# A change to a kernel

A Trainium2 kernel in Tile. Each change is traced through the code before it is run; then its result is given, and at the end why.

## The inputs

From the reference program:

~~~python
D_MODEL = 1024
BATCH = 1
SEQ = 256
DEPTH = 2
CTX_LEN = 256
GRID_W = 64
MLA_HEADS = 8
MLA_NOPE = 64
MLA_ROPE = 32
MLA_V = 64
MLA_QK = MLA_NOPE + MLA_ROPE
Q_LORA = 768
KV_LORA = 256
NA_HEADS = 8
NA_DIM = 64
NA_KH = 8
NA_KW = 16
D_FF = 4 * D_MODEL
N_BRANCH = 2
ROPE_BASE = 10000.0
ROPE_PAIRS = MLA_ROPE // 4
EPS = 1e-6
Q_BLOCK = 128
OFF_CQ = N_BRANCH * D_MODEL
OFF_CKV = OFF_CQ + Q_LORA
OFF_KR = OFF_CKV + KV_LORA
OFF_NA = OFF_KR + MLA_ROPE
IN_COLS = OFF_NA + 3 * NA_HEADS * NA_DIM
kernel_name = "hybrid_mla_natten_dit_trunk"
_drawn_inputs = setup_inputs
def setup_inputs(seed: int = 0) -> dict:
    key = jax.random.key(seed)
    ks = jax.random.split(key, 24)
    L = DEPTH
    gain = lambda k, n: 1.0 + _normal(k, (L, n), 0.1)
    return {
        "x": _normal(ks[0], (BATCH, SEQ, D_MODEL), 1.0),
        "c": _normal(ks[1], (BATCH, D_MODEL), 1.0),
        "ctx": _normal(ks[2], (BATCH, CTX_LEN, D_MODEL), 1.0),
        "c_ctx": _normal(ks[3], (D_MODEL,), 1.0),
        "w_ada": _normal(ks[4], (L, D_MODEL, 6 * D_MODEL), D_MODEL ** -0.5),
        "b_ada": _normal(ks[5], (L, 6 * D_MODEL), 0.02),
        "g_attn": gain(ks[6], D_MODEL),
        "w_in": _normal(ks[7], (L, D_MODEL, IN_COLS), D_MODEL ** -0.5),
        "g_qa": gain(ks[8], Q_LORA),
        "w_uq": _normal(ks[9], (L, Q_LORA, MLA_HEADS * MLA_QK), Q_LORA ** -0.5),
        "g_kva": gain(ks[10], KV_LORA),
        "w_ukv": _normal(ks[11], (L, KV_LORA, MLA_HEADS * (MLA_NOPE + MLA_V)), KV_LORA ** -0.5),
        "g_mla_q": gain(ks[12], MLA_QK),
        "g_mla_k": gain(ks[13], MLA_QK),
        "g_na_q": gain(ks[14], NA_DIM),
        "g_na_k": gain(ks[15], NA_DIM),
        "rpb": _normal(ks[16], (L, NA_HEADS, 2 * NA_KH - 1, 2 * NA_KW - 1), 0.1),
        "w_mla_o": _normal(ks[17], (L, MLA_HEADS * MLA_V, D_MODEL), (MLA_HEADS * MLA_V) ** -0.5),
        "w_na_o": _normal(ks[18], (L, NA_HEADS * NA_DIM, D_MODEL), (NA_HEADS * NA_DIM) ** -0.5),
        "w_out": _normal(ks[19], (L, D_MODEL, D_MODEL), D_MODEL ** -0.5),
        "g_mlp": gain(ks[20], D_MODEL),
        "w_ff1": _normal(ks[21], (L, D_MODEL, D_FF), D_MODEL ** -0.5),
        "w_ff2": _normal(ks[22], (L, D_FF, D_MODEL), D_FF ** -0.5),
    }
def setup_inputs(seed=0):
    import zlib
    import numpy as np
    out = dict(_drawn_inputs(seed))
    spreads = {}
    factors = {'g_attn': 3.37,
     'g_qa': 8.0,
     'g_kva': 3.461,
     'g_mla_q': 8.0,
     'g_mla_k': 8.0,
     'g_na_q': 8.0,
     'g_na_k': 8.0,
     'rpb': 8.0}
    for name, (base, spread) in spreads.items():
        noise = np.random.default_rng([zlib.crc32(name.encode()), seed]).standard_normal(out[name].shape)
        drawn = base * np.exp(spread * noise) if base else spread * noise
        out[name] = __import__('jax').numpy.asarray(drawn.astype(out[name].dtype))
    for name, factor in factors.items():
        out[name] = (out[name] * factor).astype(out[name].dtype)
    return out
~~~

## The kernel

This version passes the check below.

~~~python
from contextlib import ExitStack
import concourse.bass as bass
import concourse.tile as tile
from concourse import mybir
from concourse._compat import with_exitstack
F32 = mybir.dt.float32
F32R = mybir.dt.float32r
AF = mybir.ActivationFunctionType
ALU = mybir.AluOpType
AX = mybir.AxisListType.X
D = 1024
KD = 8
DEPTH = 2
LC = 256
LX = 256
TT = LC + LX
GW = 64
ROWS = LX // GW
NH = 8
NOPE = 64
RD = 32
HD = 64
QK = NOPE + RD
QL = 768
KVL = 256
DFF = 4096
OFF_CQ = 2 * D
OFF_CKV = OFF_CQ + QL
OFF_KR = OFF_CKV + KVL
OFF_NA = OFF_KR + RD
RW = 31
RPB = 15 * RW
EPS = 1e-6
NRAW, NHL, NTMP = 5, 3, 5
NG0 = 6
NSP = (3, 3, 3)
QSC = float(QK) ** -0.5
NSC = float(HD) ** -0.5
@with_exitstack
def trunk(ctx: ExitStack, tc, t):
    nc = tc.nc
    PSUM = bass.MemoryType.PSUM
    const = ctx.enter_context(tc.tile_pool(name="const", bufs=1))
    wp = ctx.enter_context(tc.tile_pool(name="w", bufs=1))
    act = ctx.enter_context(tc.tile_pool(name="act", bufs=1))
    sp = ctx.enter_context(tc.tile_pool(name="sp", bufs=1))
    pp = ctx.enter_context(tc.tile_pool(name="pp", bufs=1, space=PSUM))
    BANKS = {"A": 3, "B": 2, "C": 2, "D": 1}
    def ps(tag):
        return pp.tile([128, 512], F32, tag="ps" + tag, name="ps" + tag, bufs=BANKS[tag])
    cyc = [0]
    def psx():
        cyc[0] += 1
        return ps("ABACBAC"[cyc[0] % 7])
    ident = const.tile([128, 128], F32, name="ident")
    nc.sync.dma_start(out=ident, in_=t["ident"])
    rev = const.tile([128, 128], F32, name="rev")
    wmask = const.tile([128, GW], F32, name="wmask")
    ropec = const.tile([128, 2, 2, RD], F32, name="ropec")
    ropeq = const.tile([128, DEPTH, 2, 2, RD], F32, name="ropeq")
    gqr = const.tile([128, DEPTH, RD], F32, name="gqr")
    gkr = const.tile([128, DEPTH, RD], F32, name="gkr")
    gcm = const.tile([QK, DEPTH], F32, name="gcm")
    gcn = const.tile([128, DEPTH], F32, name="gcn")
    def bc(ap2d):
        return bass.AP(tensor=ap2d.tensor, offset=ap2d.offset, ap=[[0, 128]] + list(ap2d.ap))
    ones = const.tile([128, 4], F32, name="ones")
    nc.vector.memset(ones[:, 0:1], 1.0 / D)
    nc.vector.memset(ones[:, 1:2], 1.0 / QL)
    nc.vector.memset(ones[:, 2:3], 1.0 / KVL)
    nc.vector.memset(ones[:, 3:4], 1.0)
    mhalf = const.tile([128, 1], F32, name="mhalf")
    nc.vector.memset(mhalf, -0.5)
    NPR = 48 + 8 + 8 + 6 + 2
    prow = [const.tile([NPR, 128], F32, name=f"prow{l}") for l in range(DEPTH)]
    crow = const.tile([16, 128], F32, name="crow")
    pT = const.tile([128, DEPTH, NPR], F32, name="pT")
    cT = const.tile([128, 16], F32, name="cT")
    xT_d = tc.dram_tile([128, KD, TT], F32, name="xT_d")
    g_d = tc.dram_tile([128, 16, TT], F32, name="g_d")
    def mm3(out, sh, sl, mh, ml, first, last):
        nc.tensor.matmul(out, sh, mh, start=first, stop=False)
        nc.tensor.matmul(out, sh, ml, start=False, stop=False)
        nc.tensor.matmul(out, sl, mh, start=False, stop=last)
    def raw_tile():
        return wp.tile([128, 1024], F32, tag="raw", name="raw", bufs=NRAW)
    def hl_tile():
        hi = wp.tile([128, 1024], F32R, tag="whi", name="whi", bufs=NHL)
        lo = wp.tile([128, 1024], F32R, tag="wlo", name="wlo", bufs=NHL)
        return hi, lo
    def v3(tl, k, n):
        return tl[:, : k * n].rearrange("p (k n) -> p k n", k=k)
    def wraw(w, k0, kc, c0, cols, alt=None):
        raw = v3(alt() if alt else raw_tile(), kc, cols)
        nc.sync.dma_start(
            out=raw,
            in_=w[k0 * 128:(k0 + kc) * 128, c0:c0 + cols].rearrange("(k p) f -> p k f", p=128),
        )
        return raw
    def wsplit(src, k, n):
        hi, lo = hl_tile()
        hi, lo = v3(hi, k, n), v3(lo, k, n)
        nc.scalar.activation(out=hi, in_=src, func=AF.Copy)
        nc.vector.tensor_tensor(out=lo, in0=src, in1=hi.bitcast(F32), op=ALU.subtract)
        return hi, lo
    def proj_a(w, k0, kc, f0, nf, moves, cols, evac, bank=None):
        mh, ml = moves
        N = cols.stop - cols.start
        per = 8 // kc
        for f in range(0, nf, per):
            raw = wraw(w, k0, kc, (f0 + f) * 128, per * 128)
            h, lo = wsplit(raw, kc, per * 128)
            for j in range(per):
                fs = slice(j * 128, (j + 1) * 128)
                o = (ps(bank[(f + j) % len(bank)]) if bank else psx())[:, :N]
                for k in range(kc):
                    mm3(o, h[:, k, fs], lo[:, k, fs], mh(k)[:, cols], ml(k)[:, cols], k == 0, k == kc - 1)
                evac(f + j, o)
                flush()
                if side:
                    next(side[0], None)
    side = []
    def rsqrt(dst, src):
        n = 1
        for d in src.shape[1:]:
            n *= d
        e = mhalf[:, 0:1].to_broadcast([128, n])
        return nc.gpsimd.tensor_tensor(out=dst, in0=src, in1=e, op=ALU.pow)
    silu = const.tile([128, KD, 32], F32, name="silu")
    modT = [const.tile([128, 48, 2], F32, name=f"modT{l}") for l in range(DEPTH)]
    A1 = [const.tile([128, KD, 2], F32, name=f"A1_{l}") for l in range(DEPTH)]
    A2 = [const.tile([128, KD, 2], F32, name=f"A2_{l}") for l in range(DEPTH)]
    G1 = [const.tile([128, KD, 2], F32, name=f"G1_{l}") for l in range(DEPTH)]
    def mod_use(l, j, f, n, m):
        if j in (1, 4):
            go = 48 if j == 1 else 56
            A = (A1 if j == 1 else A2)[l]
            nc.vector.scalar_tensor_tensor(
                out=A[:, f:f + n, :], in0=m, scalar=1.0,
                in1=pT[:, l, go + f:go + f + n].unsqueeze(2).to_broadcast([128, n, 2]),
                op0=ALU.add, op1=ALU.mult)
        if j == 2:
            nc.vector.tensor_scalar(out=G1[l][:, f:f + n, :], in0=m, scalar1=0.5, scalar2=None, op0=ALU.mult)
    def ada_unit(l, j, f, bank="C", alt=None, defer=False):
        c0 = j * 8 + f
        o = ps(bank)
        for r in range(2):
            raw = wraw(t["w_ada"][l], r * 4, 4, c0 * 128, 256, alt)
            for g in range(4):
                k = r * 4 + g
                nc.tensor.matmul(
                    o[32 * g:32 * g + 32, :256], silu[:, k], raw[:, g],
                    start=(r == 0), stop=(r == 1),
                    tile_position=(0, 32 * g),
                )
        s = sp.tile([128, 256], F32, tag="ada", name="ada", bufs=2)
        nc.scalar.activation(out=s, in_=o[:, :256], func=AF.Copy)
        def second():
            o2 = ps(bank)
            for b in range(2):
                nc.tensor.transpose(o2[:, b * 128:(b + 1) * 128], s[:, b * 128:(b + 1) * 128], ident)
            m = modT[l][:, c0:c0 + 2, :]
            nc.vector.tensor_reduce(
                out=m, in_=o2[:, :256].rearrange("p (b g z) -> p b z g", b=2, g=4)[:, :, 0:2, :],
                op=ALU.add, axis=AX,
            )
            nc.vector.tensor_tensor(
                out=m, in0=m, in1=pT[:, l, c0:c0 + 2].unsqueeze(2).to_broadcast([128, 2, 2]), op=ALU.add)
            mod_use(l, j, f, 2, m)
        if not defer:
            return second()
        ada_late.append(second)
    ada_late = []
    def ada_side(l, parts, acc):
        for j in parts:
            a = acc()
            for k in range(KD):
                raw = wraw(t["w_ada"][l], k, 1, j * D, D)[:, 0]
                for z in range(2):
                    sc = silu[:, k, z:z + 1]
                    if k == 0:
                        nc.vector.tensor_scalar(out=a[:, z], in0=raw, scalar1=sc, scalar2=None, op0=ALU.mult)
                    else:
                        nc.vector.scalar_tensor_tensor(out=a[:, z], in0=raw, scalar=sc, in1=a[:, z],
                                                       op0=ALU.mult, op1=ALU.add)
                yield
            o = ps("C")
            for g in range(4):
                nc.tensor.matmul(o[32 * g:32 * g + 32, :], ones[:, 3:4].to_broadcast([128, 32]),
                                 a[:, g // 2, g % 2 * 512:g % 2 * 512 + 512], start=True, stop=True,
                                 tile_position=(0, 32 * g))
            s = sp.tile([128, TT], F32, tag="tmp", name="ada", bufs=NTMP)
            nc.scalar.activation(out=s, in_=o, func=AF.Copy)
            yield
            o = ps("C")
            for b in range(4):
                nc.tensor.transpose(o[:, b * 128:(b + 1) * 128], s[:, b * 128:(b + 1) * 128], ident)
            m = modT[l][:, j * 8:j * 8 + 8, :]
            o = o.rearrange("p (b z h i) -> p z h b i", b=4, z=2, h=2)[:, :, :, :, 0]
            for z in range(2):
                nc.vector.tensor_tensor(out=m[:, :, z].rearrange("p (h b) -> p h b", h=2), in0=o[:, z],
                                        in1=pT[:, l, j * 8:j * 8 + 8].rearrange("p (h b) -> p h b", h=2), op=ALU.add)
            mod_use(l, j, 0, 8, m)
            yield
    def r_tok(acc, T, col):
        nt = T // 128
        o = ps("D")
        for i in range(nt):
            nc.tensor.matmul(o[:, i:i + 1], acc[:, i * 128:(i + 1) * 128], ones[:, col:col + 1],
                             start=True, stop=True)
        ms = sp.tile([128, 4], F32, tag="ms", name="ms", bufs=2)
        nc.vector.tensor_scalar(out=ms[:, :nt], in0=o[:, :nt], scalar1=EPS, scalar2=None, op0=ALU.add)
        r = sp.tile([128, 4], F32, tag="rt", name="rt", bufs=4)
        rsqrt(r[:, :nt], ms[:, :nt])
        return r
    def r_bcast(r, T):
        o = ps("D")
        for i in range(T // 128):
            nc.tensor.matmul(o[:, i * 128:(i + 1) * 128], r[:, i:i + 1].to_broadcast([128, 128]), ident,
                             start=True, stop=True)
        return o
    def sumsq(xT, T):
        acc = sp.tile([128, TT], F32, tag="acc", name="acc", bufs=2)
        for k in range(KD):
            sq = sp.tile([128, TT], F32, tag="tmp", name="sq", bufs=NTMP)
            if k == 0:
                nc.scalar.activation(out=acc[:, :T], in_=xT[:, k, :], func=AF.Square)
            else:
                nc.scalar.activation(out=sq[:, :T], in_=xT[:, k, :], func=AF.Square)
                nc.vector.tensor_tensor(out=acc[:, :T], in0=acc[:, :T], in1=sq[:, :T], op=ALU.add)
        return acc
    def norm_apply(k, xT, R, A, SH, hh, hl, streams):
        T = streams[-1][1].stop
        u = sp.tile([128, TT], F32, tag="tmp", name="u", bufs=NTMP)
        for s, c in streams:
            nc.vector.scalar_tensor_tensor(out=u[:, c], in0=xT[:, k, c], scalar=A[:, k, s:s + 1],
                                           in1=R[:, c], op0=ALU.mult, op1=ALU.mult)
        for s, c in streams:
            nc.scalar.activation(out=hh[:, k, c], in_=u[:, c], func=AF.Identity, bias=SH[:, k, s:s + 1])
        for s, c in streams:
            nc.vector.scalar_tensor_tensor(out=hl[:, k, c], in0=u[:, c], scalar=SH[:, k, s:s + 1],
                                           in1=hh[:, k, c].bitcast(F32), op0=ALU.add, op1=ALU.subtract)
    def atile(tag, T=TT, dt=F32R, n=8):
        a = act.tile([128, 4096], dt, tag=tag, name=tag, bufs=2 if tag in "hG" else 1)
        return a[:, :n * T].rearrange("p (k n) -> p k n", k=n)
    def load_rows(l, eng):
        o = 0
        for src, n in ((t["b_ada"][l], 48), (t["g_attn"][l], 8), (t["g_mlp"][l], 8), (t["g_qa"][l], 6),
                       (t["g_kva"][l], 2)):
            eng.dma_start(out=prow[l][o:o + n, :], in_=src.rearrange("(r q) -> r q", q=128))
            o += n
    def rows_t(l):
        o = ps("D")
        nc.tensor.transpose(o[:, :NPR], prow[l], ident[:NPR, :NPR])
        nc.vector.tensor_copy(pT[:, l, :], o[:, :NPR])
    warm = const.tile([128, 1], F32, name="warm")
    nc.scalar.activation(out=warm, in_=mhalf, func=AF.Exp)
    nc.sync.dma_start(out=crow[0:8, :], in_=t["c"][0].rearrange("(r q) -> r q", q=128))
    nc.sync.dma_start(out=crow[8:16, :], in_=t["c_ctx"].rearrange("(r q) -> r q", q=128))
    pre_ctx = ExitStack()
    xpool = pre_ctx.enter_context(tc.tile_pool(name="pre", bufs=1))
    xT = xpool.tile([128, KD, TT], F32, name="xT")
    gcm2 = xpool.tile([NOPE, DEPTH], F32, name="gcm2")
    gcn2 = xpool.tile([128, DEPTH], F32, name="gcn2")
    xrow = act.tile([128, 4096], F32, tag="G", name="xrow", bufs=2).rearrange("p (i d) -> p i d", i=4)
    for i in range(4):
        src = t["ctx"] if i < 2 else t["x"]
        nc.gpsimd.dma_start(out=xrow[:, i], in_=src[0, (i % 2) * 128:(i % 2 + 1) * 128, :])
    load_rows(0, nc.scalar)
    o = ps("D")
    nc.tensor.transpose(o[:, :16], crow, ident[:16, :16])
    nc.vector.tensor_copy(cT, o[:, :16])
    nc.vector.memset(silu, 0.0)
    e = const.tile([128, 16], F32, name="e")
    nc.scalar.activation(out=e, in_=cT, func=AF.Exp, scale=-1.0)
    nc.vector.tensor_scalar(out=e, in0=e, scalar1=1.0, scalar2=None, op0=ALU.add)
    nc.vector.reciprocal(out=e, in_=e)
    for z in range(2):
        cs = slice(8 - 8 * z, 16 - 8 * z)
        nc.vector.tensor_tensor(out=silu[:, :, z], in0=cT[:, cs], in1=e[:, cs], op=ALU.mult)
    rows_t(0)
    def late_consts():
        dma = nc.gpsimd.dma_start
        dma(out=gqr, in_=bc(t["g_mla_q"][:, NOPE:QK]))
        dma(out=gkr, in_=bc(t["g_mla_k"][:, NOPE:QK]))
        dma(out=ropec, in_=t["rope"])
        dma(out=gcm[0:NOPE, :], in_=t["g_mla_q"][:, 0:NOPE].rearrange("l d -> d l"))
        dma(out=gcm2, in_=t["g_mla_k"][:, 0:NOPE].rearrange("l d -> d l"))
        for z in (0, HD):
            dma(out=gcn[z:z + HD, :], in_=t["g_na_q"].rearrange("l d -> d l"))
            dma(out=gcn2[z:z + HD, :], in_=t["g_na_k"].rearrange("l d -> d l"))
        dma(out=rev, in_=t["rev"])
        dma(out=wmask, in_=t["wmask"])
        load_rows(1, nc.gpsimd)
        keep, v = tc.keep_in_program_order, nc.vector
        keep(v.memset(gcm[NOPE:QK, :], 1.0))
        keep(v.tensor_scalar(out=gqr, in0=gqr, scalar1=QSC, scalar2=None, op0=ALU.mult))
        keep(v.scalar_tensor_tensor(out=gcm[0:NOPE], in0=gcm[0:NOPE], scalar=QSC, in1=gcm2, op0=ALU.mult, op1=ALU.mult))
        keep(v.scalar_tensor_tensor(out=gcn, in0=gcn, scalar=NSC, in1=gcn2, op0=ALU.mult, op1=ALU.mult))
        for l in range(DEPTH):
            keep(v.tensor_tensor(out=ropeq[:, l].rearrange("p a b d -> p (a b) d"),
                                 in0=ropec.rearrange("p a b d -> p (a b) d"),
                                 in1=gqr[:, l, :].unsqueeze(1).to_broadcast([128, 4, RD]), op=ALU.mult))
    ss0 = const.tile([128, 4], F32, name="ss0")
    for i in range(4):
        junk = xpool.tile([128, D], F32, tag="junk", name="junk", bufs=1)
        nc.scalar.activation(out=junk, in_=xrow[:, i], func=AF.Square, accum_out=ss0[:, i:i + 1])
    nc.vector.tensor_scalar(out=ss0, in0=ss0, scalar1=1.0 / D, scalar2=EPS, op0=ALU.mult, op1=ALU.add)
    r0 = sp.tile([128, 4], F32, tag="rt", name="rt", bufs=4)
    r0_ins = rsqrt(r0, ss0)
    R0p = r_bcast(r0, TT)
    R0 = sp.tile([128, TT], F32, tag="acc", name="R0", bufs=2)
    nc.scalar.activation(out=R0, in_=R0p, func=AF.Copy)
    def load_xT(k):
        o = ps("CD"[k % 2])
        for i in range(4):
            nc.tensor.transpose(o[:, i * 128:(i + 1) * 128], xrow[:, i, k * 128:(k + 1) * 128], ident)
        if k % 2:
            nc.vector.tensor_copy(xT[:, k, :], o)
        else:
            nc.scalar.activation(out=xT[:, k, :], in_=o, func=AF.Copy)
    spare = act.tile([128, 6144], F32, tag="M", name="spare", bufs=1).rearrange("p (i n) -> p i n", i=6)
    nalt = [0]
    def alt():
        nalt[0] += 1
        return spare[:, nalt[0] % 6]
    both = [(0, slice(0, LC)), (1, slice(LC, TT))]
    fill = []
    def filler(n, bank="C"):
        flush()
        for _ in range(min(n, len(fill))):
            ada_unit(*fill.pop(0), bank, None, True)
    def rms_x(xT, T, n):
        n = min(n, len(fill))
        left = list(range(6))
        if n:
            sp_ = act.tile([128, 6144], F32, tag="M", name="spare", bufs=1).rearrange("p (i n) -> p i n", i=6)
        def unit():
            if len(left) > 6 - 2 * n:
                ada_unit(*fill.pop(0), "C", lambda: sp_[:, left.pop(0)])
        acc = sumsq(xT, T)
        unit()
        r = r_tok(acc, T, 0)
        unit()
        R = r_bcast(r, T)
        unit()
        return R
    def flush():
        while ada_late:
            ada_late.pop(0)()
    for l in range(DEPTH):
        last = l == DEPTH - 1
        c_lat = slice(LC, TT)
        c_all = slice(0, TT)
        c_q = c_lat if last else c_all
        TQ = c_q.stop - c_q.start
        q0 = c_q.start // 128
        nq = TQ // 128
        w_in = t["w_in"][l]
        SH1, SH2, GT2 = modT[l][:, 0:8, :], modT[l][:, 24:32, :], modT[l][:, 40:48, :]
        if l == 0:
            R = R0
        else:
            R = rms_x(xT, TT, NSP[2])
        hh, hl = atile("h"), atile("h")
        cqp = [ps("A"), ps("A"), ps("A"), ps("B"), ps("B"), ps("C") if l else ps("C")]
        for kk in range(0, KD, 2):
            def ada2(k):
                if l == 0 and k < KD:
                    ada_unit(0, 1, k, "C", alt)
                    ada_unit(0, 0, k, "D", alt)
            if kk == 0:
                ada2(0)
            raws = [wraw(w_in, k, 1, OFF_CQ, QL) for k in (kk, kk + 1)]
            if l == 0 and kk == 0:
                for k in range(KD):
                    load_xT(k)
            ada2(kk + 2)
            for k, raw in zip((kk, kk + 1), raws):
                norm_apply(k, xT, R, A1[l], SH1, hh, hl, both)
                wh, wl = wsplit(raw, 1, QL)
                for f in range(6):
                    fs = slice(f * 128, (f + 1) * 128)
                    mm3(cqp[f][:, :TQ], wh[:, 0, fs], wl[:, 0, fs], hh[:, k, c_q], hl[:, k, c_q],
                        k == 0, k == KD - 1)
        if l == 0:
            fill += [(0, j, f) for j in (2, 4, 3, 5) for f in range(0, 8, 2)]
            fill += [(1, j, f) for j in (3, 5) for f in range(0, 8, 2)]
        if l == 0:
            with tc.issue_after(r0_ins.ins):
                late_consts()
        nc.sync.dma_start(out=xT_d, in_=xT)
        pre_ctx.close()
        ap_ctx = ExitStack()
        ap = ap_ctx.enter_context(tc.tile_pool(name=f"attn{l}", bufs=1))
        ch, cl = atile("G"), atile("G")
        def lat_evac(f, g, src, cols, acc, first):
            n = cols.stop - cols.start
            sq = acc if first else sp.tile([128, TT], F32, tag="tmp", name="sq", bufs=NTMP)
            nc.scalar.activation(out=sq[:, :n], in_=src, func=AF.Square)
            if not first:
                nc.vector.tensor_tensor(out=acc[:, :n], in0=acc[:, :n], in1=sq[:, :n], op=ALU.add)
            nc.scalar.activation(out=ch[:, f, cols], in_=src, func=AF.Copy, scale=g)
            nc.vector.scalar_tensor_tensor(out=cl[:, f, cols], in0=src, scalar=g,
                                           in1=ch[:, f, cols].bitcast(F32), op0=ALU.mult, op1=ALU.subtract)
        acck = sp.tile([128, TT], F32, tag="acc", name="acck", bufs=2)
        def ckv_evac(f, o):
            lat_evac(6 + f, pT[:, l, 70 + f:71 + f], o, c_all, acck, f == 0)
        mqk = act.tile([128, 6144], F32, tag="M", name="mqk", bufs=1)
        mqk = mqk.rearrange("p (t h d) -> p t h d", t=8, h=NH)
        mq, mk = mqk[:, 0:4], mqk[:, 4:8]
        mv = ap.tile([128, 4, NH, HD], F32, tag="v", name="mv", bufs=1)
        kr = ap.tile([128, 4, RD], F32, tag="kr", name="kr", bufs=1)
        krs = ap.tile([128, 4], F32, tag="krs", name="krs", bufs=1)
        def proj_b(load, nk, act_h, act_l, toks, N, evac):
            tiles = [load(i) for i in range(nk)]
            total = sum(len(x[2]) for x in tiles)
            for p0 in range(0, len(toks), 2):
                pair = toks[p0:p0 + 2]
                outs = [ps("A")[:, :N] for _ in pair]
                n = 0
                for wh, wl, ks in tiles:
                    for j, k in enumerate(ks):
                        for o, tk in zip(outs, pair):
                            cs = slice(tk * 128, (tk + 1) * 128)
                            mm3(o, act_h(k)[:, cs], act_l(k)[:, cs], wh[:, j], wl[:, j], n == 0, n == total - 1)
                        n += 1
                for o, tk in zip(outs, pair):
                    evac(tk, o)
        H = lambda k: hh[:, k]
        Lo = lambda k: hl[:, k]
        def loader(w, k0, c0, W, kper, kc):
            def f(i):
                raw = wraw(w, k0 + i * kper, kper, c0, W)
                h, lo = wsplit(raw, kper, W)
                return h, lo, list(range(i * kper, (i + 1) * kper))
            return f
        def small(tag, n=8, bufs=4):
            return sp.tile([128, n], F32, tag=tag, name=tag, bufs=bufs)
        def sqt():
            return sp.tile([128, TT], F32, tag="tmp", name="sq", bufs=NTMP)
        def head_ss(dst, src, n, dim, scale=1.0):
            sq = sqt()[:, :n * dim].rearrange("p (h d) -> p h d", h=n)
            nc.scalar.activation(out=sq, in_=src, func=AF.Square, scale=scale)
            nc.vector.tensor_reduce(out=dst, in_=sq, op=ALU.add, axis=AX)
        def fin_r(dst, ss, dim):
            nc.gpsimd.tensor_scalar(out=ss, in0=ss, scalar1=1.0 / dim, scalar2=EPS, op0=ALU.mult, op1=ALU.add)
            rsqrt(dst, ss)
        def hstat(name):
            return ap.tile([128, 4, NH], F32, name=name)
        def rope(z, tab, lt, n):
            a = sp.tile([128, 256], F32, tag="ro", name="ro", bufs=2)[:, :n * RD].rearrange("p (h d) -> p h d", h=n)
            b = sp.tile([128, 256], F32, tag="ro", name="ro", bufs=2)[:, :n * RD].rearrange("p (h d) -> p h d", h=n)
            cs = tab[:, lt, 0, :].unsqueeze(1).to_broadcast([128, n, RD])
            sn = tab[:, lt, 1, :].unsqueeze(1).to_broadcast([128, n, RD])
            nc.gpsimd.tensor_tensor(out=a, in0=z, in1=cs, op=ALU.mult)
            nc.gpsimd.tensor_tensor(out=b, in0=z, in1=sn, op=ALU.mult)
            for half in range(2):
                zz = z[:, :, half * 16:(half + 1) * 16]
                aa = a[:, :, half * 16:(half + 1) * 16]
                bb = b[:, :, half * 16:(half + 1) * 16]
                nc.gpsimd.tensor_tensor(out=zz[:, :, 0:8], in0=aa[:, :, 0:8], in1=bb[:, :, 8:16], op=ALU.add)
                nc.gpsimd.tensor_tensor(out=zz[:, :, 8:16], in0=aa[:, :, 8:16], in1=bb[:, :, 0:8], op=ALU.add)
        def kr_evac(o):
            z = sp.tile([128, TT], F32, tag="tmp", name="krT", bufs=NTMP)
            nc.scalar.activation(out=z[:RD, :], in_=o[:RD, :], func=AF.Copy)
            krT.append(z)
        krT = []
        def kr_tok():
            z = krT[0]
            o2 = ps("D")
            for tk in range(4):
                nc.tensor.transpose(o2[:, tk * RD:(tk + 1) * RD], z[:RD, tk * 128:(tk + 1) * 128], ident[:RD, :RD])
            o2 = o2[:, :4 * RD].rearrange("p (t d) -> p t d", t=4)
            sq = sqt()[:, :4 * RD].rearrange("p (t d) -> p t d", t=4)
            nc.scalar.activation(out=sq, in_=o2, func=AF.Square)
            nc.vector.tensor_reduce(out=krs, in_=sq, op=ALU.add, axis=AX)
            nc.vector.tensor_tensor(out=kr, in0=o2, in1=gkr[:, l, :].unsqueeze(1).to_broadcast([128, 4, RD]),
                                    op=ALU.mult)
            for lt in range(2):
                rope(kr[:, 2 + lt:3 + lt, :], ropec, lt, 1)
        proj_a(w_in, 0, KD, OFF_CKV // 128, 3, (H, Lo), c_all, lambda f, o: ckv_evac(f, o) if f < 2 else kr_evac(o),
               "CDC")
        accq = sp.tile([128, TT], F32, tag="acc", name="accq", bufs=2)
        for f in range(6):
            lat_evac(f, pT[:, l, 64 + f:65 + f], cqp[f][:, :TQ], c_q, accq, f == 0)
        rq = r_tok(accq, TQ, 1)
        rk = r_tok(acck, TT, 2)
        def gate_evac(f, o):
            g = sp.tile([128, TT], F32, tag="tmp", name="g", bufs=NTMP)
            nc.scalar.activation(out=g[:, :TQ], in_=o, func=AF.Tanh, scale=0.5)
            nc.scalar.dma_start(out=g_d[:, f, :TQ], in_=g[:, :TQ])
        ngate = [0]
        def gates(n, bank="A"):
            for _ in range(n):
                f = ngate[0]
                proj_a(w_in, 0, KD, f, 1, (H, Lo), c_q, lambda _, o: gate_evac(f, o), bank)
                ngate[0] += 1
                if l == 0:
                    filler(1, "A")
        qrs, krr, krz = hstat("qrs"), hstat("krr"), hstat("krz")
        def q_stat(tk):
            fin_r(qrs[:, tk, :], qrs[:, tk, :], QK)
            nc.gpsimd.tensor_scalar(out=qrs[:, tk, :], in0=qrs[:, tk, :], scalar1=rq[:, tk - q0:tk - q0 + 1],
                                    scalar2=0.0, op0=ALU.mult, op1=ALU.add)
        def q_fin(tk):
            z = mq[:, tk, :, NOPE:QK]
            if tk >= 2:
                rope(z, ropeq[:, l], tk - 2, NH)
            else:
                nc.gpsimd.tensor_tensor(out=z, in0=z, in1=gqr[:, l, :].unsqueeze(1).to_broadcast([128, NH, RD]),
                                        op=ALU.mult)
        def k_stat(tk):
            ss = krr[:, tk, :]
            nc.gpsimd.tensor_scalar(out=ss, in0=ss, scalar1=krs[:, tk:tk + 1], scalar2=0.0, op0=ALU.add, op1=ALU.add)
            fin_r(krr[:, tk, :], ss, QK)
            nc.gpsimd.tensor_scalar(out=krz[:, tk, :], in0=krr[:, tk, :], scalar1=rk[:, tk:tk + 1], scalar2=0.0,
                                    op0=ALU.mult, op1=ALU.add)
        for h0, n in ((0, 3), (3, 3), (6, 2)):
            def evac(tk, o):
                dst = mq[:, tk, h0:h0 + n, :]
                nc.scalar.activation(out=dst, in_=o.rearrange("p (h d) -> p h d", h=n), func=AF.Copy)
                head_ss(qrs[:, tk, h0:h0 + n], dst, n, QK, rq[:, tk - q0:tk - q0 + 1])
                if h0 == 6:
                    q_stat(tk)
            proj_b(loader(t["w_uq"][l], 0, h0 * QK, n * QK, 3, 2), 2, lambda k: ch[:, k], lambda k: cl[:, k],
                   list(range(q0, 4)), n * QK, evac)
            if h0 == 0:
                kr_tok()
        for hf in range(2):
            def evac(tk, o):
                hs = slice(hf * 4, (hf + 1) * 4)
                src = o.rearrange("p (h d) -> p h d", h=4)
                rs = rk[:, tk:tk + 1]
                dst = mk[:, tk, hs, 0:NOPE]
                nc.vector.tensor_copy(dst, src[:, :, 0:NOPE])
                nc.scalar.activation(out=mv[:, tk, hs, :], in_=src[:, :, NOPE:128], func=AF.Copy, scale=rs)
                head_ss(krr[:, tk, hs], dst, 4, NOPE, rs)
                if hf == 1:
                    k_stat(tk)
            proj_b(loader(t["w_ukv"][l], 0, hf * 512, 512, 2, 1), 1, lambda k: ch[:, 6 + k], lambda k: cl[:, 6 + k],
                   [0, 1, 2, 3], 512, evac)
        def k_fin(tk):
            z = mk[:, tk, :, 0:NOPE]
            nc.gpsimd.tensor_tensor(out=z, in0=z, in1=krz[:, tk, :].unsqueeze(2).to_broadcast([128, NH, NOPE]),
                                    op=ALU.mult)
            nc.gpsimd.tensor_tensor(out=mk[:, tk, :, NOPE:QK], in0=kr[:, tk, :].unsqueeze(1).to_broadcast([128, NH, RD]),
                                    in1=krr[:, tk, :].unsqueeze(2).to_broadcast([128, NH, RD]), op=ALU.mult)
        for tk in range(4):
            k_fin(tk)
        for tk in range(q0, 4):
            q_fin(tk)
        gates(NG0, "B")
        def qk_tile():
            return ap.tile([128, 512], F32R, tag="qk", name="qk", bufs=8)
        def split_ps(hi, lo, src, g=None):
            if g is None:
                nc.scalar.activation(out=hi, in_=src, func=AF.Copy)
                nc.vector.tensor_tensor(out=lo, in0=src, in1=hi.bitcast(F32), op=ALU.subtract)
            else:
                nc.scalar.activation(out=hi, in_=src, func=AF.Copy, scale=g)
                nc.vector.scalar_tensor_tensor(out=lo, in0=src, scalar=g, in1=hi.bitcast(F32),
                                               op0=ALU.mult, op1=ALU.subtract)
        def prep_mla(h):
            o = ps("C")
            for tk in range(q0, 4):
                nc.tensor.transpose(o[:QK, tk * 128:(tk + 1) * 128], mq[:, tk, h, :], ident)
            qh, ql = qk_tile(), qk_tile()
            split_ps(qh[:QK, c_q], ql[:QK, c_q], o[:QK, c_q], gcm[:, l:l + 1])
            o = ps("C")
            for tk in range(4):
                nc.tensor.transpose(o[:QK, tk * 128:(tk + 1) * 128], mk[:, tk, h, :], ident)
            kh, kl = qk_tile(), qk_tile()
            split_ps(kh[:QK, :], kl[:QK, :], o[:QK, :])
            return qh, ql, kh, kl, h
        def score_mla(o, p, tk, K):
            qh, ql, kh, kl, _ = p
            cs = slice(tk * 128, (tk + 1) * 128)
            mm3(o, qh[:QK, cs], ql[:QK, cs], kh[:QK, :K], kl[:QK, :K], True, True)
        na_pair = {}
        def prep_na(h):
            if h % 2 == 0:
                cs = slice(h * HD, (h + 2) * HD)
                o = ps("C")
                for tk in range(q0, 4):
                    nc.tensor.transpose(o[:, tk * 128:(tk + 1) * 128], nqk[:, tk, cs], rev if tk >= 2 else ident)
                qh, ql = qk_tile(), qk_tile()
                split_ps(qh[:, c_q], ql[:, c_q], o[:, c_q], gcn[:, l:l + 1])
                o = ps("C")
                for tk in range(4):
                    nc.tensor.transpose(o[:, tk * 128:(tk + 1) * 128], nqk[:, 4 + tk, cs], ident)
                kh, kl = qk_tile(), qk_tile()
                split_ps(kh, kl, o)
                na_pair[0] = (qh, ql, kh, kl)
            bias = ap.tile([128, 2, ROWS, GW], F32, tag="bias", name="bias", bufs=2)
            for row in range(ROWS):
                src = bass.AP(tensor=t["rpb"].tensor, offset=(l * NH + h) * RPB + (7 - row) * RW + 15 - (GW - 1),
                              ap=[[1, GW], [RW, ROWS], [1, GW]])
                pr = (row % 2) * 64
                nc.sync.dma_start(out=bias[pr:pr + 64, row // 2], in_=src)
            nc.gpsimd.tensor_tensor(out=bias.rearrange("p a i j -> p (a i) j"), in0=bias.rearrange("p a i j -> p (a i) j"),
                                    in1=wmask.unsqueeze(1).to_broadcast([128, 2 * ROWS, GW]), op=ALU.add)
            return na_pair[0] + (bias, (h % 2) * HD)
        def score_na(o, p, tk, K):
            qh, ql, kh, kl, bias, z = p
            cs = slice(tk * 128, (tk + 1) * 128)
            zs = slice(z, z + HD)
            mm3(o, qh[zs, cs], ql[zs, cs], kh[zs, :K], kl[zs, :K], True, True)
            if tk >= 2:
                b = bias[:, tk - 2].rearrange("p i j -> p (i j)")
                nc.vector.tensor_tensor(out=o[:, LC:TT], in0=o[:, LC:TT], in1=b, op=ALU.add)
        def soft(p, score, toks, K, perm):
            P = []
            for tk in toks:
                o = ps("B")[:, :K]
                score(o, p, tk, K)
                nm = small("nm", 1)
                nc.vector.tensor_reduce(out=nm, in_=o, op=ALU.max, axis=AX, negate=True)
                pt = ap.tile([128, TT], F32, tag="P", name="P", bufs=4)
                s = small("sm", 1)
                sc = 1.0
                if score is score_mla:
                    sc = qrs[:, tk, p[4]:p[4] + 1]
                    nm2 = small("nm2", 1)
                    nc.vector.tensor_tensor(out=nm2, in0=nm, in1=sc, op=ALU.mult)
                    nm = nm2
                nc.scalar.activation(out=pt[:, :K], in_=o, func=AF.Exp, bias=nm, scale=sc, accum_out=s)
                ri = small("ri", 1)
                nc.vector.reciprocal(out=ri, in_=s)
                nc.vector.tensor_scalar(out=pt[:, :K], in0=pt[:, :K], scalar1=ri, scalar2=None, op0=ALU.mult)
                P.append(pt)
            out = []
            for kp in range(K // 256):
                o = ps("C")
                for kt in range(2):
                    for i, pt in enumerate(P):
                        nc.tensor.transpose(o[:, kt * 256 + i * 128:kt * 256 + (i + 1) * 128],
                                            pt[:, (kp * 2 + kt) * 128:(kp * 2 + kt + 1) * 128], perm if K == TT else ident)
                pT_ = ap.tile([128, 2, 256], F32, tag="PT", name="PT", bufs=4)
                if kp == 0:
                    nc.scalar.activation(out=pT_, in_=o.rearrange("p (a n) -> p a n", a=2), func=AF.Copy)
                else:
                    nc.vector.tensor_copy(pT_, o.rearrange("p (a n) -> p a n", a=2))
                out.append(pT_)
            return out
        def attend(prep, score, vsel, ev, perm):
            groups = ([] if last else [([0, 1], LC, 0)]) + [([2, 3], TT, 1)]
            nxt = prep(0)
            for hp in range(NH // 2):
                pa = nxt
                pb = prep(2 * hp + 1)
                yo = ps("D")
                for gi, (toks, K, st) in enumerate(groups):
                    ta = soft(pa, score, toks, K, perm)
                    if gi == len(groups) - 1 and hp < NH // 2 - 1:
                        nxt = prep(2 * hp + 2)
                    tb = soft(pb, score, toks, K, perm)
                    oc = slice(st * 256, (st + 1) * 256)
                    nkt = K // 128
                    for kt in range(nkt):
                        def av(z, tr):
                            return nc.tensor.matmul(
                                yo[z * 64:(z + 1) * 64, oc], vsel(kt, 2 * hp + z), tr[kt // 2][:, kt % 2, :],
                                start=kt == 0, stop=kt == nkt - 1, tile_position=(0, z * 64))
                        first = av(1, tb)
                        with tc.issue_after(first.ins):
                            av(0, ta)
                ev(hp, yo[:, c_q])
        yv = act.tile([128, 4096], F32, tag="G", name="yv", bufs=2)
        y1 = yv[:, :2048].rearrange("p (k n) -> p k n", k=4)
        nv = yv[:, 2048:].rearrange("p (t n) -> p t n", t=4)
        def ev_y1(hp, o):
            nc.scalar.activation(out=y1[:, hp, c_q], in_=o, func=AF.Copy)
        attend(prep_mla, score_mla, lambda kt, h: mv[:, kt, h, :], ev_y1, ident)
        nqk = act.tile([128, 4096], F32, tag="G", name="nqk", bufs=2).rearrange("p (t n) -> p t n", t=8)
        nrs = ap.tile([128, 8, NH], F32, name="nrs")
        def chunk_na(part, half, toks):
            def evac(tk, o):
                cs = slice(half * 256, (half + 1) * 256)
                if part == 2:
                    nc.scalar.activation(out=nv[:, tk, cs], in_=o, func=AF.Copy)
                    return
                i = 4 * part + tk
                nc.scalar.activation(out=nqk[:, i, cs], in_=o, func=AF.Copy)
                head_ss(nrs[:, i, half * 4:half * 4 + 4], nqk[:, i, cs].rearrange("p (h d) -> p h d", h=4), 4, HD)
                if half == 1:
                    fin_r(nrs[:, i, :], nrs[:, i, :], HD)
                    z = nqk[:, i, :].rearrange("p (h d) -> p h d", h=NH)
                    nc.gpsimd.tensor_tensor(out=z, in0=z, in1=nrs[:, i, :].unsqueeze(2).to_broadcast([128, NH, HD]),
                                            op=ALU.mult)
            proj_b(loader(w_in, 0, OFF_NA + part * 512 + half * 256, 256, 4, 8), 2, H, Lo, toks, 256, evac)
        for part in (1, 0, 2):
            for half in range(2):
                chunk_na(part, half, list(range(q0, 4)) if part == 0 else [0, 1, 2, 3])
        ym = act.tile([128, 6144], F32R, tag="M", name="ym", bufs=1).rearrange("p (z k n) -> p z k n", z=3, k=4)
        nc.scalar.activation(out=ym[:, 2, :, c_q], in_=y1[:, :, c_q], func=AF.Copy)
        def ev_y2(hp, o):
            nc.scalar.activation(out=ym[:, 0, hp, c_q], in_=o, func=AF.Copy)
            nc.vector.tensor_tensor(out=ym[:, 1, hp, c_q], in0=o, in1=ym[:, 0, hp, c_q].bitcast(F32), op=ALU.subtract)
        attend(prep_na, score_na, lambda kt, h: nv[:, kt, h * HD:(h + 1) * HD], ev_y2, rev)
        gates(16 - ngate[0])
        ap_ctx.close()
        po_ctx = ExitStack()
        po = po_ctx.enter_context(tc.tile_pool(name=f"post{l}", bufs=1))
        xT = po.tile([128, KD, TQ], F32, name="xT")
        gh, gl = atile("h", TQ), atile("h", TQ)
        y1l = po.tile([128, 4096], F32R, tag="fl", name="y1l", bufs=1)[:, :2048].rearrange("p (k n) -> p k n", k=4)
        for k in range(4):
            nc.vector.tensor_tensor(out=y1l[:, k, c_q], in0=y1[:, k, c_q], in1=ym[:, 2, k, c_q].bitcast(F32),
                                    op=ALU.subtract)
        wa, wb = t["w_mla_o"][l], t["w_na_o"][l]
        ys = ((lambda k: ym[:, 2, k, c_q], lambda k: y1l[:, k, c_q]), (lambda k: ym[:, 0, k, c_q], lambda k: ym[:, 1, k, c_q]))
        for f in range(0, 8, 2):
            if f == 4:
                nc.scalar.dma_start(out=xT, in_=xT_d[:, :, c_q])
            wab = [wsplit(wraw(w_, 0, 4, f * 128, 256), 4, 256) for w_ in (wa, wb)]
            for j in range(2):
                zs = [None, None]
                fs = slice(j * 128, (j + 1) * 128)
                g2 = po.tile([128, 2, TT], F32, tag="g2", name="g2", bufs=2)
                nc.scalar.dma_start(out=g2[:, :, :TQ], in_=g_d[:, f + j:f + j + 9:8, :TQ])
                for b in (1, 0):
                    (h, lo), (yh, yl) = wab[b], ys[b]
                    o = psx()[:, :TQ]
                    for k in range(4):
                        mm3(o, h[:, k, fs], lo[:, k, fs], yh(k), yl(k), k == 0, k == 3)
                    zs[b] = o
                for b in range(2):
                    nc.vector.scalar_tensor_tensor(out=g2[:, b, :TQ], in0=g2[:, b, :TQ], scalar=1.0, in1=zs[b],
                                                   op0=ALU.add, op1=ALU.mult)
                m = sp.tile([128, TT], F32, tag="tmp", name="m", bufs=NTMP)
                nc.gpsimd.tensor_tensor(out=m[:, :TQ], in0=g2[:, 0, :TQ], in1=g2[:, 1, :TQ], op=ALU.add)
                nc.scalar.activation(out=gh[:, f + j, :], in_=m[:, :TQ], func=AF.Copy)
                nc.gpsimd.tensor_tensor(out=gl[:, f + j, :], in0=m[:, :TQ], in1=gh[:, f + j, :].bitcast(F32),
                                        op=ALU.subtract)
        streams = [(1, slice(0, LX))] if last else both
        loc = slice(0, TQ)
        def res_add(gate):
            def f_(f, o):
                for s, c in streams:
                    nc.vector.scalar_tensor_tensor(out=xT[:, f, c], in0=o[:, c], scalar=gate[:, f, s:s + 1],
                                                   in1=xT[:, f, c], op0=ALU.mult, op1=ALU.add)
            return f_
        proj_a(t["w_out"][l], 0, KD, 0, 8, (lambda k: gh[:, k], lambda k: gl[:, k]), loc, res_add(G1[l]))
        if l == 0:
            rows_t(1)
        R = rms_x(xT, TQ, NSP[l])
        mh, ml = atile("G", TQ), atile("G", TQ)
        for k in range(KD):
            norm_apply(k, xT, R, A2[l], SH2, mh, ml, streams)
        def ff1(g):
            if g % 2 == 1:
                ah, al = atile("h", TQ), atile("h", TQ)
            else:
                ah = act.tile([128, 4096], F32R, tag="M", name="fa", bufs=1)[:, :8 * TQ].rearrange("p (k n) -> p k n", k=8)
                al = po.tile([128, 4096], F32R, tag="fl", name="fl", bufs=1)[:, :8 * TQ].rearrange("p (k n) -> p k n", k=8)
            def ev(f, o):
                r = sp.tile([128, TT], F32, tag="tmp", name="r", bufs=NTMP)
                nc.scalar.activation(out=r[:, :TQ], in_=o, func=AF.Relu)
                s = sp.tile([128, TT], F32, tag="tmp", name="s", bufs=NTMP)
                nc.vector.tensor_tensor(out=s[:, :TQ], in0=r[:, :TQ], in1=r[:, :TQ], op=ALU.mult)
                nc.scalar.activation(out=ah[:, f, :], in_=s[:, :TQ], func=AF.Copy)
                nc.gpsimd.tensor_tensor(out=al[:, f, :], in0=s[:, :TQ], in1=ah[:, f, :].bitcast(F32), op=ALU.subtract)
            proj_a(t["w_ff1"][l], 0, KD, g * 8, 8, (lambda k: mh[:, k], lambda k: ml[:, k]), loc, ev)
            return ah, al
        if last:
            xo = [po.tile([128, D], F32, tag="xo", name="xo", bufs=2) for _ in range(2)]
        def emit_out(f):
            o = ps("C")
            for i in range(2):
                nc.tensor.transpose(o[:, i * 128:(i + 1) * 128], xT[:, f, i * 128:(i + 1) * 128], ident)
            for i in range(2):
                nc.vector.tensor_copy(xo[i][:, f * 128:(f + 1) * 128], o[:, i * 128:(i + 1) * 128])
                if f % 4 == 3:
                    cs = slice((f - 3) * 128, (f + 1) * 128)
                    (nc.sync, nc.scalar)[i].dma_start(out=t["out"][0, i * 128:(i + 1) * 128, cs], in_=xo[i][:, cs])
        def ff2(g, a):
            add = res_add(GT2)
            def ev(f, o):
                add(f, o)
                if last and g == 3 and f:
                    emit_out(f - 1)
            proj_a(t["w_ff2"][l], g * 8, 8, 0, 8, (lambda k: a[0][:, k], lambda k: a[1][:, k]), loc, ev)
            if last and g == 3:
                emit_out(KD - 1)
        if l == 0:
            acc1 = lambda: po.tile([128, 2, D], F32, tag="ada", name="ada", bufs=1)
            side.append(ada_side(1, (1, 0, 2, 4), acc1))
        prev = ff1(0)
        for g in range(1, 4):
            cur = ff1(g)
            ff2(g - 1, prev)
            prev = cur
        ff2(3, prev)
        flush()
        side.clear()
        pre_ctx = po_ctx
    po_ctx.close()
_INS = ["x", "c", "ctx", "c_ctx", "w_ada", "b_ada", "g_attn", "w_in", "g_qa", "w_uq", "g_kva", "w_ukv",
        "g_mla_q", "g_mla_k", "g_na_q", "g_na_k", "rpb", "w_mla_o", "w_na_o", "w_out", "g_mlp", "w_ff1", "w_ff2"]
def _consts():
    import numpy as np
    pairs = RD // 4
    inv = (np.float32(10000.0) ** (-np.arange(pairs, dtype=np.float32) / np.float32(pairs))).astype(np.float32)
    tok = np.arange(LX)
    ar = (tok // GW).astype(np.float32)[:, None] * inv
    ac = (tok % GW).astype(np.float32)[:, None] * inv
    cr, sr, cc, sc = (f(a).astype(np.float32) for a in (ar, ac) for f in (np.cos, np.sin))
    C = np.concatenate([cr, cr, cc, cc], 1)
    S = np.concatenate([sr, -sr, sc, -sc], 1)
    rope = np.stack([C, S], 1).reshape(2, 128, 2, RD).transpose(1, 0, 2, 3)
    col = np.arange(GW)
    st = np.clip(col - 8, 0, GW - 16)
    ok = (col[None, :] >= st[:, None]) & (col[None, :] < st[:, None] + 16)
    m = np.where(ok, np.float32(0), np.float32(-1e30)).astype(np.float32)[::-1]
    z = np.zeros((GW, GW), np.float32)
    j = np.eye(GW, dtype=np.float32)[::-1]
    return {
        "ident": np.eye(128, dtype=np.float32),
        "rev": np.ascontiguousarray(np.block([[j, z], [z, j]]), np.float32),
        "rope": np.ascontiguousarray(rope, np.float32),
        "wmask": np.ascontiguousarray(np.concatenate([m, m], 0)),
    }
def kernel(**inputs):
    import numpy as _np
    import concourse.bacc as _bacc
    import concourse.tile as _tile
    from concourse import mybir as _mybir
    from concourse.bass_utils import run_bass_kernel_spmd as _run
    nc = _bacc.Bacc("TRN2", target_bir_lowering=False, num_devices=1)
    arrays, t = {}, {}
    src = {n: _np.ascontiguousarray(inputs[n]) for n in _INS}
    src.update(_consts())
    for name, a in src.items():
        arrays[f"in_{name}_dram"] = a
        t[name] = nc.dram_tensor(f"in_{name}_dram", a.shape, _mybir.dt.from_np(a.dtype), kind="ExternalInput").ap()
    t["out"] = nc.dram_tensor("out_0_dram", (1, LX, D), F32, kind="ExternalOutput").ap()
    with _tile.TileContext(nc) as tc:
        trunk(tc, t)
    r = _run(nc, [arrays], core_ids=[0])
    return r.results[0]["out_0_dram"]
~~~

## The check

Each version is built for the chip and then run in the instruction-level simulator with its race detector on. The run must end, and the outputs must be finite and agree with the reference within bounds. A version can fail by a data race, a semaphore race, a deadlock, NaN or inf, wrong values, a read of memory that it has not written, or a refusal by the build. The simulator fills memory that was never written with NaN and refuses most reads of bytes that still belong to an earlier tile. Tile gives a tile its slot at its first write; tiles of one tag take their slots in the order in which the code first writes them, while other ready work may be reordered; a deadlock over slots is found when the kernel is built. The race detector takes semaphore waits and drains, with what follows from them, as order. Queue order serves between TensorE's matmuls and transposes, except in the row-tile case below; on another engine it does not order a compute instruction's write after an earlier compute instruction's read, whatever the distance. It also counts as data races, when nothing orders them, two engines on one PSUM bank and 32-partition quadrant, reads included; two matmuls from different row tiles of one tiling mode into one bank and quadrant; and two Pool instructions in which different Q7 cores both read or both write the same 16 partitions, the cores being counted from each operand's start partition. A wait on an engine's compute instruction covers its earlier compute instructions. Most reads of SBUF or PSUM bytes last written under another tensor's name are refused, padding included.

## Change 1, to the kernel above

~~~diff
--- before.py
+++ after.py
@@ -171,8 +171,8 @@
             return second()
         ada_late.append(second)
     ada_late = []
-    def ada_side(l, parts, acc):
-        for j in parts:
+    def ada_side(parts, acc):
+        for l, j in parts:
             a = acc()
             for k in range(KD):
                 raw = wraw(t["w_ada"][l], k, 1, j * D, D)[:, 0]
@@ -384,7 +384,7 @@
                     mm3(cqp[f][:, :TQ], wh[:, 0, fs], wl[:, 0, fs], hh[:, k, c_q], hl[:, k, c_q],
                         k == 0, k == KD - 1)
         if l == 0:
-            fill += [(0, j, f) for j in (2, 4, 3, 5) for f in range(0, 8, 2)]
+            fill += [(0, 3, f) for f in range(0, 8, 2)]
             fill += [(1, j, f) for j in (3, 5) for f in range(0, 8, 2)]
         if l == 0:
             with tc.issue_after(r0_ins.ins):
@@ -496,7 +496,7 @@
                 f = ngate[0]
                 proj_a(w_in, 0, KD, f, 1, (H, Lo), c_q, lambda _, o: gate_evac(f, o), bank)
                 ngate[0] += 1
-                if l == 0:
+                if l == 0 and ngate[0] > 6:
                     filler(1, "A")
         qrs, krr, krz = hstat("qrs"), hstat("krr"), hstat("krz")
         def q_stat(tk):
@@ -689,6 +689,11 @@
                     nc.gpsimd.tensor_tensor(out=z, in0=z, in1=nrs[:, i, :].unsqueeze(2).to_broadcast([128, NH, HD]),
                                             op=ALU.mult)
             proj_b(loader(w_in, 0, OFF_NA + part * 512 + half * 256, 256, 4, 8), 2, H, Lo, toks, 256, evac)
+            if side:
+                next(side[0], None)
+                next(side[0], None)
+        if l == 0:
+            side.append(ada_side(((0, 2), (0, 4)), lambda: ap.tile([128, 2, D], F32, tag="v", name="ada", bufs=1)))
         for part in (1, 0, 2):
             for half in range(2):
                 chunk_na(part, half, list(range(q0, 4)) if part == 0 else [0, 1, 2, 3])
@@ -699,6 +704,9 @@
             nc.vector.tensor_tensor(out=ym[:, 1, hp, c_q], in0=o, in1=ym[:, 0, hp, c_q].bitcast(F32), op=ALU.subtract)
         attend(prep_na, score_na, lambda kt, h: nv[:, kt, h * HD:(h + 1) * HD], ev_y2, rev)
         gates(16 - ngate[0])
+        if side:
+            for _ in side.pop():
+                pass
         ap_ctx.close()
         po_ctx = ExitStack()
         po = po_ctx.enter_context(tc.tile_pool(name=f"post{l}", bufs=1))
@@ -785,7 +793,7 @@
                 emit_out(KD - 1)
         if l == 0:
             acc1 = lambda: po.tile([128, 2, D], F32, tag="ada", name="ada", bufs=1)
-            side.append(ada_side(1, (1, 0, 2, 4), acc1))
+            side.append(ada_side(((0, 5), (1, 1), (1, 0), (1, 2), (1, 4)), acc1))
         prev = ff1(0)
         for g in range(1, 4):
             cur = ff1(g)
~~~

### Trace

1. The diff, hunk by hunk.
 - `ada_side(parts, acc)` now takes (l, j) pairs. It touches `modT[l]`, `pT[:, l]`, the `raw` and `tmp` tags, and PSUM tag C.
 - `fill` loses (0,2), (0,4) and (0,5). It keeps 4 units of (0,3) and then 8 units of layer 1, j = 3 and 5.
 - `filler` in `gates` runs only when `l == 0 and ngate[0] > 6`.
 - `chunk_na` gains two `next(side[0], None)` per call. For l == 0, a generator for (0,2) and (0,4) is appended, with accumulator tag "v" in `ap`.
 - After `gates(16 - ngate[0])`, `side.pop()` is drained.
 - The feed-forward generator now starts with (0,5), then (1,1), (1,0), (1,2), (1,4).

2. Generator variables. `for l, j in parts` binds `l` locally, so the loop variable of `trunk` is untouched. `mod_use(l, j, 0, 8, m)` gets the pair's own l: (0,2) writes `G1[0]`, (0,4) writes `A2[0]`, and (0,5) leaves its result in `modT[0][:, 40:48]`. The arithmetic is otherwise unchanged.

3. Accumulator tag "v". Does the new tile fit and free properly? `mv` is [128, 4, 8, 64] F32, or 2048 floats per partition. The accumulator is [128, 2, 1024], also 2048 floats, so the slot does not grow. `mv` is last read in the first `attend`, as `mv[:, kt, h, :]`. The first accumulator write comes in `chunk_na`, after that `attend` in program order, so the slot wait points backward. The second accumulator, (0,4), is first written after the four column-tile matmuls of (0,2) that read the first one. The second `attend` takes values from `nv`, not `mv`. This closes: no cycle over "v" and no late read of `mv`.

4. Trip counts of the attention-phase generator. Each part yields 8 times in the k loop, once after the copy and once at the end: 10 trips, so 20 for two parts. Six `chunk_na` calls give 12 trips. Calls 1 to 4 take trips 1–8 (k = 0..7 of (0,2)), call 5 takes trips 9 and 10 (the reduce and transpose that write `G1[0]`), and call 6 takes trips 11 and 12 (k = 0, 1 of (0,4)). The `gates` calls give one trip per `proj_a` of nf = 1, so ten gates bring the total to 22, and trip 20 is reached at the eighth. The drain then finds nothing left. `G1[0]` is read by `res_add(G1[l])` and `A2[0]` by the later `norm_apply`, both after this. Closed.

5. The `tmp` tile `s` lives from trip 9 to trip 10, back to back in one `chunk_na`, or across one gate at trips 19 and 20. With NTMP = 5, one gate tile `g` between them leaves slots free. In PSUM, each `ps("C")` is evacuated before the generator takes the next. No slot trouble here.

6. Feed-forward generator: is (0,5) ready for `res_add(GT2)`? `ff1(0)` and `ff1(1)` each make 8 trips, 16 in all, before `ff2(0)`; (0,5) finishes at trip 10. Five parts need 50 trips, and 4 × 8 + 4 × 8 = 64 are available. Every layer 1 part therefore completes before `side.clear()`. Closed.

7. The `fill` order is next. The list is now 12 long: (0,3,0), (0,3,2), (0,3,4), (0,3,6), (1,3,0), (1,3,2), (1,3,4), (1,3,6), (1,5,0), (1,5,2), (1,5,4), (1,5,6). `gates(NG0, "B")` with NG0 = 6 raises `ngate[0]` from 0 to 6, so no filler runs. `gates(16 - ngate[0])` is 10 gates, with `ngate[0]` going 7 to 16; every one exceeds 6, so `filler(1, "A")` runs 10 times. Pops 1 to 4 are (0,3), which `SH2` needs before `norm_apply`, so that part is served. Pops 5 to 10 are layer 1: (1,3,0) through (1,5,2).

8. What does a layer 1 unit read, and who has written it by then? Its matmuls read `silu` and `t["w_ada"][1]`, both available. Its deferred `second` runs
 `nc.vector.tensor_tensor(out=m, in0=m, in1=pT[:, l, c0:c0 + 2]...)` with l = 1 and c0 = 24 for (1,3,0). `pT[:, 1, :]` is written only by `rows_t(1)`: `nc.vector.tensor_copy(pT[:, l, :], o[:, :NPR])`. The early call is `rows_t(0)`. `late_consts` calls `load_rows(1, nc.gpsimd)`, which fills `prow[1]` and not `pT`. `rows_t(1)` stands after the `w_out` `proj_a` of layer 0, just before `rms_x(xT, TQ, NSP[l])`.

9. Could the deferral carry `second` past `rows_t(1)`? The fifth pop happens in the gate where `ngate[0]` is 11. The next gate's `proj_a` calls `flush()` after its `evac`, and `filler` itself begins with `flush()`. So the seconds of pops 5 to 9 run inside the gate loop. The tenth is flushed by the first `flush()` in the `w_out` `proj_a`, still ahead of `rows_t(1)`. Six layer 1 seconds thus precede the writer in program order.

10. Would dependency tracking reorder the pair? Tile orders accesses by the traced program. With the read of `pT[:, 1, 24:26]` traced first, `rows_t(1)` becomes a write after that read and is held behind it, so no schedule rescues it. `pT` is a const tile with its slot taken at `rows_t(0)`, so the build has an address. The bytes of row l = 1 simply have no writer yet.

11. Before the change, sixteen layer 0 units stood first in `fill`, exactly matched by sixteen gate fillers, so the first layer 1 unit fell in `rms_x`, after `rows_t(1)`. The shortened list breaks that match. The two leftover units, (1,5,4) and (1,5,6), run in `rms_x` with n = 2 and would be sound.

12. Weighing. The slot reuse of "v", the trip counts and the new `modT` orders close. The certain fault on every schedule is the VectorE add reading `pT[:, 1, 24:26]` before anything has written it. The simulator has NaN there. The first failure forecast is the read of never-written memory itself.

Verdict before the run: it reads memory that it has not written, or goes out of bounds (chance of passing: 3 in 100).

### Result

The version read memory that it had not written, or went out of bounds.

~~~text
RuntimeError: Attempt to read data for sbuf tensor pT_90 (id: 20) accessed memory that's uninitialized
~~~

## Trying a fix

Steps 8 to 11 found this fault: the message's `pT_90` is the tile `pT`, read at row 1 by the layer 1 units' `second` before `rows_t(1)` has written it. The repair tried here puts that write ahead of `gates(16 - ngate[0])`; `prow[1]` is already loaded by `late_consts` there.

~~~diff
--- before.py
+++ after.py
@@ -704,4 +704,6 @@
             nc.vector.tensor_tensor(out=ym[:, 1, hp, c_q], in0=o, in1=ym[:, 0, hp, c_q].bitcast(F32), op=ALU.subtract)
         attend(prep_na, score_na, lambda kt, h: nv[:, kt, h * HD:(h + 1) * HD], ev_y2, rev)
+        if l == 0:
+            rows_t(1)
         gates(16 - ngate[0])
         if side:
@@ -751,6 +753,4 @@
             return f_
         proj_a(t["w_out"][l], 0, KD, 0, 8, (lambda k: gh[:, k], lambda k: gl[:, k]), loc, res_add(G1[l]))
-        if l == 0:
-            rows_t(1)
         R = rms_x(xT, TQ, NSP[l])
         mh, ml = atile("G", TQ), atile("G", TQ)
~~~

All six layer 1 seconds in the gate loop, and the two in `rms_x`, now follow the write of `pT[:, 1, :]`. The moved transpose takes the one D bank after the last `yo` has been evacuated, and nothing in the gates takes D, so no slot cycle appears. The remaining risk is a second fault in the reuse of tag "v" or in the generator's PSUM C tiles; the trip counts of 20 and 50 speak against it. Chance of passing: 88 in 100.

The patched version passed the check.

The pass confirms that writing `pT[:, 1, :]` ahead of the gate fillers is enough, and that nothing else in the change fails the check. The patch cures the fault and keeps the whole change; six layer 1 units are still popped in the gates. It gives up only the late place of `rows_t(1)`, which by the code could also stand right after `late_consts()` (not run). One count above needs a correction: only five of the six layer 1 seconds run in the gate loop. The sixth, of (1,5,2), runs at the first `flush()` in the `w_out` `proj_a`, as step 9 says, and it too follows the moved `rows_t(1)`. The patched version was not run on a chip.

## Why change 1 failed

Uninitialized SBUF may not be read by a VectorE instruction: the rule comes from the check and its message. Before the change a count protected these lines: 16 layer 0 units for 16 gate fillers, so that no layer 1 unit was popped before `rows_t(1)`. That the refused read is the one of the first layer 1 unit is likely. By the code a chip would be harmed too: leftover bytes would enter `modT[1]` (not run).

The trace in hindsight. Steps 7 and 8 decided it: ten fillers against four layer 0 units, and a `pT` row whose writer comes later. Step 9 showed that the deferral does not carry the read past that write. Recounted, the 20 attention-phase trips against 22, the 50 feed-forward trips against 64, and the two units left for `rms_x` hold. The patched version keeps the "v" accumulator, the trip counts and the late (0,5), so its pass settles those doubts as sound in the simulator.

To carry over. When a change alters a work list or the number of calls that drain it, recount which items each call now takes, and check that everything those items read has been written by then.
